# A change to a kernel

A Trainium2 kernel in raw Bass for eight cores. Each change is traced through the code before it is run; then its result is given, and at the end why.

## The inputs

From the reference program:

~~~python
D_MODEL = 1024
BATCH = 1
SEQ = 1024
DEPTH = 2
DEC_BATCH = 1
DEC_SEQ = 64
PAST_LEN = 2048
CHUNK = 64
D_MIX = D_MODEL
ATTN_WIDTH = D_MIX // 2
RET_WIDTH = D_MIX - ATTN_WIDTH
N_HEADS = 8
HEAD_DIM = ATTN_WIDTH // N_HEADS
N_KV_HEADS = 2
KV_GROUP = N_HEADS // N_KV_HEADS
KV_WIDTH = N_KV_HEADS * HEAD_DIM
IDX_HEADS = 8
IDX_DIM = 64
TOPK_MAX = 256
Q_BLOCK = 128
RET_HEADS = 4
RET_DK = RET_WIDTH // RET_HEADS
RET_DV = RET_WIDTH // RET_HEADS
PLE_DIM = 256
RMS_EPS = 1e-6
NEG_INF = -1e30
ATTN_SCALE = HEAD_DIM ** -0.5
IDX_SCALE = IDX_DIM ** -0.5
IDX_HEAD_SCALE = IDX_HEADS ** -0.5
ROPE_BASE = 10000.0
SPLIT_SIZES = (ATTN_WIDTH, KV_WIDTH, KV_WIDTH, ATTN_WIDTH,
               IDX_HEADS * IDX_DIM, IDX_DIM, IDX_HEADS,
               RET_HEADS * RET_DK, RET_HEADS * RET_DK, RET_HEADS * RET_DV, RET_WIDTH)
D_IN = sum(SPLIT_SIZES)
kernel_name = "hybrid_dsa_retention_stream_step"
_drawn_inputs = setup_inputs
def setup_inputs(seed: int = 0) -> dict:
    key = jax.random.key(seed)
    ks = jax.random.split(key, 20)
    f32 = jnp.float32
    nrm = lambda k, shape, s: jax.random.normal(k, shape, f32) * s
    return {
        "x_prompt": nrm(ks[0], (BATCH, SEQ, D_MODEL), 1.0),
        "x_sample": nrm(ks[1], (DEC_BATCH, DEC_SEQ, D_MODEL), 1.0),
        "cache_k": nrm(ks[2], (DEPTH, DEC_BATCH, PAST_LEN, N_KV_HEADS, HEAD_DIM), 1.0),
        "cache_v": nrm(ks[3], (DEPTH, DEC_BATCH, PAST_LEN, N_KV_HEADS, HEAD_DIM), 1.0),
        "cache_k_idx": nrm(ks[4], (DEPTH, DEC_BATCH, PAST_LEN, IDX_DIM), 1.0),
        "state_ret": nrm(ks[5], (DEPTH, DEC_BATCH, RET_HEADS, RET_DK, RET_DV), 0.5),
        "p_prompt": nrm(ks[6], (DEPTH, BATCH, SEQ, PLE_DIM), 1.0),
        "p_sample": nrm(ks[7], (DEPTH, DEC_BATCH, DEC_SEQ, PLE_DIM), 1.0),
        "w_in": nrm(ks[8], (DEPTH, D_MODEL, D_IN), D_MODEL ** -0.5),
        "w_out": nrm(ks[9], (DEPTH, D_MIX, D_MODEL), D_MIX ** -0.5),
        "norm_g": 1.0 + nrm(ks[10], (DEPTH, D_MODEL), 0.05),
        "q_norm_g": 1.0 + nrm(ks[11], (DEPTH, HEAD_DIM), 0.05),
        "k_norm_g": 1.0 + nrm(ks[12], (DEPTH, HEAD_DIM), 0.05),
        "ret_norm_g": 1.0 + nrm(ks[13], (DEPTH, RET_WIDTH), 0.05),
        "ple_proj": nrm(ks[14], (DEPTH, PLE_DIM, D_MODEL), PLE_DIM ** -0.5),
        "ple_gate": nrm(ks[15], (DEPTH, D_MODEL, D_MODEL), D_MODEL ** -0.5),
        "ple_norm_g": 1.0 + nrm(ks[16], (DEPTH, D_MODEL), 0.05),
    }
def setup_inputs(seed=0):
    import zlib
    import numpy as np
    out = dict(_drawn_inputs(seed))
    spreads = {}
    factors = {'q_norm_g': 8.0, 'ple_norm_g': 4.689}
    for name, (base, spread) in spreads.items():
        noise = np.random.default_rng([zlib.crc32(name.encode()), seed]).standard_normal(out[name].shape)
        drawn = base * np.exp(spread * noise) if base else spread * noise
        out[name] = __import__('jax').numpy.asarray(drawn.astype(out[name].dtype))
    for name, factor in factors.items():
        out[name] = (out[name] * factor).astype(out[name].dtype)
    return out
~~~

## The kernel

This version passes the check below. Parts that the changes do not touch are left out, as marked.

~~~python
from contextlib import ExitStack
import concourse.bass as bass
from concourse import mybir
D = 1024
SEQ, DEC, PAST = 1024, 64, 2048
DEPTH = 2
HEADS, KV, HD = 8, 2, 64
IH = 8
RH, RD = 4, 128
PLE = 256
TOPK = 256
CHUNK = 64
EPS = 1e-6
P = 128
SAMPLE = SEQ // P
TILES = SAMPLE + 1
KT = D // P
# ... lines 18 to 20 left out
H_SCALE, W_SCALE = 16.0, 64.0
# ... lines 22 to 26 left out
AQ, AK, AG, IQ, IK = 0, 512, 768, 1280, 1792
RQ, RK, RV, RG = 1864, 2376, 2888, 3400
KVI = 2 * KV * HD + HD + IH
# ... lines 30 to 34 left out
ROLES = [
# ... lines 36 to 52 left out
        self.filled, self.freed, self.n, self.ap = filled, freed, n, ap
class Ring:
    def __init__(self, aps, sems):
        self.aps, self.sems, self.count = aps, sems, 0
    def next(self):
        i, n = self.count % len(self.aps), self.count // len(self.aps)
        self.count += 1
        return Use(self.sems[i][0], self.sems[i][1], n, self.aps[i])
def heads(ap, n, w):
    return ap.rearrange("p (h d) -> p h d", h=n, d=w)
def build(nc, I, O):
    role = nc.values_load(I["role"][0:1, 0:1], min_val=0, max_val=CORES - 1,
                          skip_runtime_bounds_check_because="the host gives each core its number")
    with ExitStack() as shared:
# ... lines 67 to 71 left out
        PS = shared.enter_context(nc.psum_tensor("PS", [P, 8 * 512], mybir.dt.float32))
# ... lines 73 to 87 left out
        def roles(n):
            core, tiles, own = ROLES[n]
# ... lines 90 to 97 left out
def program(nc, I, O, core, tiles, own_last, PS, lasting, sets, spills):
# ... lines 99 to 101 left out
    bank = [PS[:, 512 * i:512 * i + 512] for i in range(8)]
# ... lines 103 to 105 left out
        def landed(layer, j, n=None):
# ... lines 107 to 110 left out
    n_all = len(tiles)
# ... lines 112 to 115 left out
    def y_landed(layer, j, n=None):
# ... lines 117 to 121 left out
    SCORE_AT, at = {}, 0
# ... lines 123 to 129 left out
    with ExitStack() as ctx:
# ... lines 131 to 135 left out
        SC = sb("SC", [P, max(SCORES, 2 * P + KT * KVI)])
        KIT = sb("KIT", [P, 2 * (PAST + DEC) if sampled else 3 * SEQ])
# ... lines 138 to 143 left out
        U = sb("U", [P, 13312])
# ... lines 145 to 152 left out
        ST = sb("ST", [P, RH, RD])
        wi = sb("wi", [P, n_all, IH])
        wi_pair = sb("wi_pair", [P, IH // 2])
        st = sb("st", [P, 160])
# ... lines 157 to 162 left out
        half = sb("half", [P, 16])
# ... lines 164 to 191 left out
        def weight(layer, c):
            slot = (SLOT_OF_SAMPLE if sampled else SLOT_OF)[layer + c // CHUNKS][c % CHUNKS]
            if slot is None:
                late = SC[:, 2 * P:2 * P + KT * KVI].bitcast(f16)
                return late.rearrange("p (x k n) -> p x k n", x=2, k=KT)
# ... lines 197 to 209 stand in the diff
                stage = staging[n % len(staging)]
                if c == "V":
# ... lines 212 to 231 left out
            def load(sp, n):
                c, k = pieces[n]
                stage, _, _, _ = parts(n)
                if n >= len(staging):
                    before = n - len(staging)
                    name, count = split_to(before + 1)[pool_has(before)]
                    sp.wait_ge(S(name), count)
# ... lines 239 to 247 left out
                sp.dma_start(stage, src).then_inc(s_stage[n % len(staging)], 16)
            def high(act, n):
                stage, hi, _, gain = parts(n)
                act.wait_ge(s_stage[n % len(staging)], 16 * (n // len(staging) + 1))
                nc.scalar.activation(hi, stage, ACT.Copy, scale=gain).then_inc(S("whi"), 1)
            def low(dve, n):
# ... lines 254 to 258 left out
            def low_pool(pool, n):
                if not pool_has(n):
                    return
# ... lines 262 to 268 stand in the diff
            return place[t] * P
        def projection(layer, b, t, c, r, ks=range(KT)):
            w, here, slot = KVI if c == 0 else 512, slice(column(t), column(t) + r), weight(layer, c)
            for k in ks:
                for x, y in ((0, 0), (0, 1), (1, 0)):
                    last = nc.tensor.matmul(b.ap[0:r, 0:w], H16[:, x, k, here], slot[:, y, k, 0:w],
                                            start=k == 0 and x + y == 0, stop=k == KT - 1 and x == 1)
            return last
# ... lines 277 to 286 left out
        def hidden_low(dve, b, t, k0, scale, n, r, apart=False):
            dve.wait_ge(S("hhi"), n + 1)
            for x, y, src in of_bank(b, r, apart):
                last = nc.vector.scalar_tensor_tensor(H16[:, 1, k0 + x:k0 + y, column(t):column(t) + r], src, scale,
                                                      H16[:, 0, k0 + x:k0 + y, column(t):column(t) + r], ALU.mult, ALU.subtract)
            last.then_inc(b.freed, 1)
# ... lines 293 to 303 left out
        for layer in range(DEPTH):
            run_layer = (layer, tiles if layer == 0 else own_last)
            own = run_layer[1]
# ... lines 307 to 314 left out
            solo = gated and n_own == 1
# ... lines 316 to 323 left out
            if not gated:
                S, ring_sems, s_stage = use_set(0)
                Hs = scratch([1024] * 6 + [512] * 4 + [KVI] * 3 + [P] * 7 + [2 * P] * 3)
                HS, HN, JUNK = Hs[0:3], Hs[3:5], Hs[5]
                KVS, KN, KI2, KSQ, KD = Hs[10:13], Hs[13:16], Hs[16:19], Hs[19], Hs[20:23]
                first_pieces = KT if layer == 0 else 0
                load_piece, high, low, low_pool, split_to, n_pieces = splitter(layer, loads[0], Hs[6:10] + [U[:, 12288:12800]],
                                                                           shared_from=None if n_all == 1 else first_pieces)
# ... lines 332 to 337 left out
                rA, rT = Ring(bank[0:2], ring_sems[0:2]), Ring(bank[2:5], ring_sems[2:5])
# ... lines 339 to 360 left out
                with nc.Block() as block:
                    @block.sync
                    def _(sp):
# ... lines 364 to 375 left out
                        first = share(0)[:5]
# ... lines 377 to 418 left out
                                    hidden_high(act, use["T", i, j], tiles[i], 4 * j, H_SCALE, P)
# ... lines 420 to 511 left out
                                    hidden_low(dve, use["T", i, j], tiles[i], 4 * j, H_SCALE, 2 * i + j, P)
# ... lines 513 to 608 left out
            else:
                S, ring_sems, s_stage = use_set(0)
                Hs = scratch([1024] * 7 + [P] * 4 + [512] * 3 + [KVI] * 3 + [40] + [P] * 3 + [2 * P] * 3)
                HS, HN, TH, JUNK = Hs[0:3], Hs[3:5], Hs[5], Hs[6]
                KN, KSQ, stages = Hs[7:10], Hs[10], Hs[11:14] + [U[:, 12288 + 512 * j:12800 + 512 * j] for j in range(2)]
# ... lines 614 to 616 left out
                load_piece, high, low, low_pool, split_to, n_pieces = splitter(layer, loads[0], stages, shared_from=0)
# ... lines 618 to 625 left out
                rA, rT, rG = Ring(bank[1:2], ring_sems[1:2]), Ring(bank[2:5], ring_sems[2:5]), Ring(bank[5:8], ring_sems[5:8])
# ... lines 627 to 643 left out
                with nc.Block() as block:
# ... lines 645 to 729 left out
                    def _(pool):
                        for s in range(n_all + 2):
                            if s >= 2:
# ... lines 733 to 741 left out
                                nc.gpsimd.tensor_scalar(wi[:, gate_order[u]], src[:, 2 * P + HD:KVI], IH ** -0.5, 0.0, ALU.mult, ALU.add).then_inc(S("vki"), 1)
                                pool.wait_ge(S("ksq"), 2 * u + 2)
                                k2 = KSS[:, 2 * u:2 * u + 2]
                                nc.gpsimd.tensor_scalar(k2, k2, 1.0 / HD, EPS, ALU.mult, ALU.add).then_inc(S("krs"), 1)
                                pool.wait_ge(S("krs"), 2 * u + 1)
                                nc.gpsimd.tensor_tensor(KRS[:, 2 * u:2 * u + 2], k2, half[:, 0:2], ALU.pow).then_inc(S("krs"), 1)
                            if s < n_all:
                                pool.wait_ge(S("ss"), s + 1)
                                nc.gpsimd.tensor_scalar(SS[:, s:s + 1], SS[:, s:s + 1], 1.0 / D, EPS, ALU.mult, ALU.add).then_inc(S("pchain"), 1)
                                pool.wait_ge(S("pchain"), s + 1)
                                nc.gpsimd.tensor_tensor(RS[:, s:s + 1], SS[:, s:s + 1], half[:, 0:1], ALU.pow).then_inc(S("rs"), 1)
# ... lines 753 to 755 left out
                    def _(dve):
                        def gated_half(s, j):
# ... lines 758 to 761 left out
                            nc.vector.scalar_tensor_tensor(TH[:, x], TH[:, x], 1.0, PG[s % 2][:, x], ALU.add, ALU.mult).then_inc(S("gth"), 1)
                            dve.wait_ge(S("gth"), 2 * s + j + 1)
# ... lines 764 to 770 stand in the diff
                                dve.wait_ge(S("khi"), u + 1)
                                nc.vector.scalar_tensor_tensor(KI16[1][:, c0:c0 + P], b.ap[:, P:2 * P], I_SCALE, KI16[0][:, c0:c0 + P], ALU.mult, ALU.subtract)
# ... lines 773 to 775 left out
                            if 2 <= s <= n_all + 1:
# ... lines 777 to 796 left out
                                for x in range(2):
                                    last = nc.vector.tensor_copy(KD[u % 3].rearrange("p (g x d) -> p g x d", g=2, x=2)[:, :, x], kn)
# ... lines 799 to 807 stand in the diff
                                if s >= 2:
                                    b = use["T", s - 2, 1]
                                    dve.wait_ge(b.filled, b.n + 1)
                                nc.vector.tensor_scalar(HN[s % 2], HS[s % 3], RS[:, s:s + 1], None, ALU.mult).then_inc(S("hn"), 1)
# ... lines 812 to 814 left out
                    def _(pe):
                        def gate(s, j):
# ... lines 817 to 819 left out
                            projection(0, b, at(s), 10 + j, P).then_inc(b.filled, 1)
# ... lines 821 to 830 left out
                        def keys_and_values(u):
# ... lines 832 to 835 left out
                            if u == 0:
                                for split, count in split_to(KT):
                                    pe.wait_ge(S(split), count)
                            if b.n:
                                pe.wait_ge(b.freed, b.n)
                            projection(layer, b, at(u), 0, P).then_inc(b.filled, 1)
# ... lines 842 to 851 left out
                        for s in range(n_all + 1):
# ... lines 853 to 858 left out
                            elif s:
                                b = first_use(1, 0)
                                projection(layer, b, searched[0], 1, P).then_inc(b.filled, 1)
                            if s >= 1:
# ... lines 863 to 868 stand in the diff
            PREFIX = KIT[:, LMAX // 2:LMAX].bitcast(f16)
            SIGNS = KIT[:, LMAX // 2:LMAX].bitcast(bf16)
# ... lines 871 to 881 left out
            def count_signs(act, first, last, source):
                for n in range(first, last):
# ... lines 884 to 888 left out
                    nc.scalar.activation(SIGNS[:, 0:length(t)], source(k), ACT.Sign, bias=bound(k),
                                         accum_out=tally(k)).then_inc(S("tally"), 1)
# ... lines 891 to 898 left out
            def search_ranks(dve):
                s = S("sc")
                for j, t in enumerate(searched):
                    if j:
                        dve.wait_ge(s, j)
                    nc.vector.tensor_scalar(MARKS[:, 0:length(t)], tile_scores(j), 0.0, -float(TOPK), ALU.is_ge, ALU.add,
                                            accum_out=lost[:, j:j + 1]).then_inc(s, 1)
# ... lines 906 to 959 left out
            def selection(dve, t, marks, prefix, n, k):
# ... lines 961 to 970 left out
                elif k == 1:
                    nc.vector.tensor_scalar(marks, z, th, -float(TOPK), ALU.is_gt, ALU.add, accum_out=lost[:, j:j + 1]).then_inc(s, 1)
# ... lines 973 to 984 left out
            if solo:
                t, last_tile = own[0], n_all - 1
                B, sems_b, _ = use_set(1)
                S, sems_c, s_stage = use_set(2)
                X, T2, XR = U[:, 0:1024], U[:, 1024:2048], [U[:, 2048:3072], U[:, 3072:4096]]
                RVB, RGB, QRT, KRT, INB = [U[:, 4096:4608], U[:, 4608:5120]], U[:, 5120:5632], U[:, 5632:6144], U[:, 6144:6656], U[:, 6656:7168]
                REL = [U[:, 5120:6144], U[:, 6144:7168]]
                M1, AT, QT, GT, TANH = (U[:, at:at + 512] for at in (7168, 7680, 8192, 8704, 9216))
                IQB, IQT, QT = AT.bitcast(f16), GT.bitcast(f16), QT.bitcast(f16)
                PIN, PIN16 = U[:, 9728:9984], U[:, 9984:10240].bitcast(f16).rearrange("p (x n) -> p x n", x=2)
                stages = [U[:, 10624 + 512 * j:11136 + 512 * j] for j in range(5)]
                ident16 = U[:, 13184:13248].bitcast(f16)
                SQ, QF, QN = SC[:, 0:512], SC[:, 512:1024], SC[:, 1024:1536].bitcast(f16)
# ... lines 998 to 1004 stand in the diff
                score = SC[:, SCORE_AT[t]:SCORE_AT[t] + L]
                key_groups = [range(a, min(a + 4, n_all)) for a in range(0, n_all, 4)]
                n_groups = len(key_groups)
                logits = lambda h: KIT[:, SEQ * (h % 3):SEQ * (h % 3) + L]
                def parts_of_query(x):
                    where = lambda g: QN.rearrange("r (h x d) -> r h x d", h=HEADS, x=2)[:, 4 * g:4 * g + 4, x ^ g]
# ... lines 1011 to 1017 stand in the diff
                    ready_at[c] = len(piece_of)
                chunk_of = {"aq": 2, "ag": 3, "rq": 4, "rg": 7, "gate0": 10, "gate1": 11}
                chunk_of.update({f"rk{i}": 5 for i in range(n_all)})
                chunk_of.update({f"rv{i}": 6 for i in range(n_all)})
                slot_user = {7: "aq", 8: "ag", 9: "rq", 10: f"rk{last_tile}", 11: f"rv{last_tile}"}
                order = []
                rounds_done, pieces_done = 0, 0
                def rounds_to(n):
                    nonlocal rounds_done
                    while rounds_done < min(n, BITS):
# ... lines 1028 to 1031 left out
                        if rounds_done == BITS:
                            order.append(("FOUND",))
                def pieces_to(n):
                    nonlocal pieces_done
# ... lines 1036 to 1048 stand in the diff
                atoms, following = [], {}
                def after(n, *steps):
# ... lines 1051 to 1060 stand in the diff
                        atoms[-1].append(("DEC", i))
                    elif name[:2] == "rv":
                        atoms[-1].append(("RVC", i))
                        if i < last_tile:
# ... lines 1065 to 1074 left out
                    elif name == "rq":
                        atoms[-1].append(("DEC", "q"))
                        after(4, ("TQ",))
                        after(5, ("TQC",))
# ... lines 1079 to 1093 stand in the diff
                    nonlocal used_atoms
                    if used_atoms < len(atoms):
# ... lines 1096 to 1104 stand in the diff
                    if used_atoms > SEARCHED:
                        k = SELECT * (used_atoms - SEARCHED - 1) // (CHOSEN - SEARCHED)
                        order += [("SEL", x) for x in range(k, SELECT * (used_atoms - SEARCHED) // (CHOSEN - SEARCHED))]
                for h in range(3):
                    order.append(("QK", h))
# ... lines 1110 to 1118 stand in the diff
                            order.extend(late)
                            late.clear()
                        order.append(("P", e, k))
                        ahead += 1
                        if k == n_groups - 1 and e + 3 < HEADS:
                            order.append(("QK", e + 3))
                            late.append(("EXP", e + 3))
# ... lines 1126 to 1150 stand in the diff
                    elif kind == "REL":
                        use[what] = rR.next()
                    elif kind == "QK":
                        use[what] = rQ.next()
                    elif kind in ("U", "INNER", "O"):
# ... lines 1156 to 1162 stand in the diff
                with nc.Block() as block:
                    @block.sync
                    def _(sp):
# ... lines 1166 to 1172 left out
                        for what in order:
                            if what[0] == "W" and what[1] + 5 < n_pieces:
                                load_piece(sp, what[1] + 5)
                            elif what[0] == "XIN":
                                sp.wait_ge(B("rot"), 5 * (n_all + 1))
                                sp.dma_start(HR, y_tile(t)).then_inc(S("h_in0"), 16)
                            elif what == ("ST", last_tile):
                                sp.wait_ge(B("state"), n_all + 1)
                                sp.dma_start(O["new_state_ret_prompt"][layer, 0].rearrange("h d e -> d h e"), ST[:]).then_inc(s_state_out, 16)
                            elif what[0] == "GATED":
                                x = slice(512 * what[1], 512 * what[1] + 512)
                                sp.wait_ge(S("gp"), what[1] + 1)
                                sp.dma_start(y_tile(t)[:, x], HR[:, x]).then_inc(y_landed(layer, what[1])[0], 16)
# ... lines 1186 to 1189 left out
                    def _(act):
# ... lines 1191 to 1199 left out
                        for what in order:
# ... lines 1201 to 1230 left out
                            elif kind == "ROUND":
# ... lines 1232 to 1238 left out
                                nc.scalar.activation(SIGNS[:, 0:L], word_halves(t, 1) if n < HIGH_BITS else score, ACT.Sign, bias=bound(0),
                                                     accum_out=tally(0)).then_inc(B("tally"), 1)
# ... lines 1241 to 1260 left out
                            elif kind == "TQC":
                                act.wait_ge(B("scored"), IH)
# ... lines 1263 to 1265 left out
                            elif kind == "OSQ":
                                w = use["O",]
                                act.wait_ge(w.filled, w.n + 1)
                                nc.scalar.activation(M1, w.ap, ACT.Square).then_inc(B("sq"), 1)
                            elif kind == "MTRC":
                                hidden_high(act, use["MTR",], t, 4, RETAINED, P)
# ... lines 1272 to 1279 stand in the diff
                            elif kind == "EXP":
                                h = what[1]
                                act.wait_ge(S("max"), h + 1)
                                nc.scalar.activation(logits(h), logits(h), ACT.Exp, bias=NM[:, h % 4:h % 4 + 1], accum_out=DEN[:, h:h + 1]).then_inc(S("prob"), 1)
                            elif kind == "P":
                                m, w = nth_group[what[1:]], len(key_groups[what[2]]) * P
                                act.wait_ge(b.filled, b.n + 1)
                                if m >= 3:
                                    act.wait_ge(S("used"), m - 2)
# ... lines 1289 to 1300 stand in the diff
                                x = 512 * what[1]
                                act.wait_ge(b.filled, b.n + 1)
                                nc.scalar.activation(TH[:, x:x + 512], b.ap, ACT.Tanh, scale=0.5 * UNIT).then_inc(b.freed, 1)
                    @block.gpsimd
                    def _(pool):
# ... lines 1306 to 1317 left out
                        for what in order:
# ... lines 1319 to 1329 left out
                            elif kind == "QSS":
                                pool.wait_ge(S("qss"), 1)
                                nc.gpsimd.tensor_scalar(QSS, QSS, 1.0 / HD, EPS / UNIT ** 2, ALU.mult, ALU.add).then_inc(S("qrs"), 1)
                                pool.wait_ge(S("qrs"), 1)
                                nc.gpsimd.tensor_tensor(QRS, QSS, half[:, 0:8], ALU.pow).then_inc(S("qrs"), 1)
                            elif kind == "MSS":
                                pool.wait_ge(B("mss"), 1)
                                nc.gpsimd.tensor_scalar(MSS, MSS, 1.0 / RD, EPS, ALU.mult, ALU.add).then_inc(B("mrs"), 1)
                                pool.wait_ge(B("mrs"), 1)
# ... lines 1339 to 1347 stand in the diff
                        nc.vector.tensor_copy(ident16, ident[:]).then_inc(B("both"), 1)
                        nc.vector.memset(ST[:], 0.0).then_inc(B("state"), 1)
                        nth_hidden = {"MTRC": 0, "MTC": 1, "TC": 2}
                        for what in order:
# ... lines 1352 to 1354 left out
                            elif kind == "IQ":
                                w = use["iq"]
                                dve.wait_ge(B("qhi"), 1)
                                nc.vector.scalar_tensor_tensor(index_part(1), heads(w.ap, IH, HD), UNIT * I_SCALE, index_part(0), ALU.mult, ALU.subtract).then_inc(w.freed, 1)
                            elif kind == "QSS":
                                dve.wait_ge(S("sq"), 1)
                                nc.vector.tensor_reduce(QSS, heads(SQ, 8, HD), AX.X, ALU.add).then_inc(S("qss"), 1)
                            elif kind == "QF":
                                w = use["aq"]
                                dve.wait_ge(S("qrs"), 2)
                                nc.vector.tensor_tensor(heads(QF, HEADS, HD), heads(w.ap, HEADS, HD), QRS.unsqueeze(2).to_broadcast([P, HEADS, HD]), ALU.mult).then_inc(w.freed, 1)
# ... lines 1366 to 1453 left out
                            elif kind == "QK":
# ... lines 1455 to 1460 left out
                                nc.vector.tensor_tensor_reduce(out=logits(h), in0=b.ap[:, 0:L], in1=score, scale=HD ** -0.5 / (Q_SCALE * K_SCALE), scalar=-3e38,
                                                               op0=ALU.add, op1=ALU.max, accum_out=mx).then_inc(b.freed, 1)
                                dve.wait_ge(b.freed, b.n + 1)
                                nc.vector.tensor_scalar(NM[:, h % 4:h % 4 + 1], mx, -1.0, None, ALU.mult).then_inc(S("max"), 1)
# ... lines 1465 to 1468 left out
                            elif kind == "MIX":
                                w = use["o"]
                                dve.wait_ge(S("prob"), HEADS)
                                nc.vector.reciprocal(RDEN, DEN).then_inc(S("rden"), 1)
                                dve.wait_ge(S("rden"), 1)
                                dve.wait_ge(S("used"), len(pairs))
                                nc.vector.tensor_tensor(heads(AT, 8, HD), heads(w.ap, 8, HD), RDEN.unsqueeze(2).to_broadcast([P, 8, HD]), ALU.mult).then_inc(w.freed, 1)
# ... lines 1476 to 1479 left out
                            elif kind == "ADD":
                                x = slice(512 * what[1], 512 * what[1] + 512)
                                w = use["OUT", what[1]]
                                if what[1] == 0:
                                    dve.wait_ge(S("h_in0"), 16)
# ... lines 1485 to 1492 stand in the diff
                                j = what[1]
                                x = slice(512 * j, 512 * j + 512)
                                w, v = use["GATE", j], use["PP", j]
                                dve.wait_ge(v.freed, v.n + 1)
                                dve.wait_ge(w.freed, w.n + 1)
                                nc.vector.scalar_tensor_tensor(TH[:, x], TH[:, x], 1.0, PP[:, x], ALU.add, ALU.mult).then_inc(S("gth"), 1)
                                dve.wait_ge(S("gth"), j + 1)
                                nc.vector.scalar_tensor_tensor(HR[:, x], TH[:, x], 0.5, HR[:, x], ALU.mult, ALU.add).then_inc(S("gp"), 1)
                    @block.tensor
                    def _(pe):
# ... lines 1503 to 1505 left out
                        def weights_of(c):
                            if c in ready_at:
                                for split, count in split_to(ready_at[c]):
                                    pe.wait_ge(S(split), count)
# ... lines 1510 to 1527 left out
                        for what in order:
# ... lines 1529 to 1594 left out
                            elif kind == "MTR":
                                pe.wait_ge(B("m1"), 1)
                                transposed(b, M1, ident[:])
                            elif kind == "PP":
                                weights_of("PLE")
                                pe.wait_ge(S("part_lo"), 2)
                                free(b)
                                x = 512 * what[1]
                                for k in range(2):
                                    for p, w in ((0, 0), (0, 1), (1, 0)):
                                        last = nc.tensor.matmul(b.ap, PIN16[:, p, k * P:k * P + P], WP16[:, w, k, x:x + 512],
                                                                start=k + p + w == 0, stop=k == 1 and p == 1)
# ... lines 1607 to 1637 left out
                            elif kind == "V":
# ... lines 1639 to 1641 left out
                                for j, kt in enumerate(key_groups[n]):
                                    for x, y in ((0, 0), (0, 1), (1, 0)):
                                        last = nc.tensor.matmul(o.ap[:, h * HD:h * HD + HD], PT[m % 3][:, 512 * x + j * P:512 * x + j * P + P],
                                                                V16[:, kt, y, HD * (h // 4):HD * (h // 4) + HD],
                                                                start=kt == 0 and x + y == 0, stop=x == 1 and kt == last_tile)
                                last.then_inc(S("used"), 1)
                            elif kind == "MT":
# ... lines 1649 to 1655 stand in the diff
                                    for j in range(2):
                                        w = use["T", j]
                                        pe.wait_ge(w.freed, w.n + 1)
# ... lines 1659 to 1667 left out
            load_piece, high, low, low_pool, split_to, n_pieces = splitter(layer, loads[1], Q2[7:11])
            IQB, IQT, REL = [q.bitcast(f16) for q in Q2[0:2]], [q.bitcast(f16) for q in [Q2[11]] + Q2[2:4]], Q2[4:7]
# ... lines 1670 to 1676 left out
            rA, rT = Ring(bank[0:1], ring_sems[0:1]), Ring(bank[1:2], ring_sems[1:2])
            rS = Ring([PS[:, 1024 * j:1024 * j + 1024] for j in range(1, 4)], ring_sems[2:5])
# ... lines 1679 to 1842 left out
            load_piece, high, low, low_pool, split_to, n_pieces = splitter(layer, loads[2], Q3[4:8])
            SQ, TH, QF = Q3[0], Q3[1], Q3[8]
            TOP = U[:, 10240:12288]
            QT, GT = [TOP[:, 512 * j:512 * j + 512].bitcast(f16) for j in range(2)], [TOP[:, 512 * j:512 * j + 512] for j in range(2, 4)]
            QN, QTS = [q.bitcast(f16) for q in Q3[2:4]], QT[0]
# ... lines 1848 to 1856 left out
            QSS, QRS = st[:, 0:16], st[:, 16:32]
            rA, rT, _ = rings()
# ... lines 1859 to 2029 left out
            RVB, RGB, QRT, KRT, INB, M1 = Q4[4:6], Q4[6:8], Q4[8], Q4[9], Q4[10], Q4[11]
            SQ = M1
            TH = Q4[15]
            load_piece, high, low, low_pool, split_to, n_pieces = splitter(layer, loads[3], Q4[12:15])
            later = lambda i: range(n_pieces * i // n_all, n_pieces * (i + 1) // n_all) if i < n_all else ()
            MSS, MRS = st[:, 0:4], st[:, 4:8]
# ... lines 2036 to 2038 left out
            rA, rT, _ = rings()
# ... lines 2040 to 2069 left out
            with nc.Block() as block:
# ... lines 2071 to 2086 left out
                def _(act):
                    low_half = lambda k: tile_scores(NV + k)
                    def count(i, slot):
# ... lines 2090 to 2132 left out
                            hidden_high(act, use["MT", u], tiles[u], 4, 0.5 * UNIT * H_SCALE, rows(tiles[u]))
# ... lines 2134 to 2243 left out
                            hidden_low(dve, use["MT", u], tiles[u], 4, 0.5 * UNIT * H_SCALE, nth_own[u], rows(tiles[u]))
# ... lines 2245 to 2321 left out
            PT, AT = [q.bitcast(f16) for q in Q5[0:3]], Q5[3]
            G = GT
            HR, HN, TH, PIN = Q5[4:6], Q5[6], Q5[7], Q5[8]
            PIN16 = Q5[9].bitcast(f16).rearrange("p (x n) -> p x n", x=2)
            marks5, prefix5 = Q5[10].bitcast(bf16), Q5[11].bitcast(f16)
            PP = Q5[15]
            load_piece, high, low, low_pool, split_to, n_pieces = splitter(layer, loads[4], Q5[12:15] + [U[:, 12288 + 512 * j:12800 + 512 * j] for j in range(2)], shared_from=0, every=1 if deferred else 2)
# ... lines 2329 to 2332 left out
            _, rT, rS = rings()
# ... lines 2334 to 2363 left out
            order, late, made = [], [], []
# ... lines 2365 to 2626 left out
                            nc.gpsimd.tensor_scalar(NSS[0:r, u:u + 1], NSS[0:r, u:u + 1], 1.0 / D, EPS, ALU.mult, ALU.add).then_inc(S("nrs"), 1)
                            pool.wait_ge(S("nrs"), 2 * u + 1)
                            nc.gpsimd.tensor_tensor(NRS[0:r, u:u + 1], NSS[0:r, u:u + 1], half[0:r, 0:1], ALU.pow).then_inc(S("nrs"), 1)
# ... lines 2630 to 2637 left out
                            w = use["P", last, len(groups(ORDER[work[last][0]])) - 1]
# ... lines 2639 to 2697 left out
                            nc.vector.tensor_scalar(HN[0:r], hr, NRS[0:r, u:u + 1], None, ALU.mult).then_inc(S("nhn"), 1)
# ... lines 2699 to 2849 left out
    half = RD // 2
# ... lines 2851 to 2913 left out
~~~

## The check

Each version is built for the chip and then run in the instruction-level simulator with its race detector on. The run must end, and the outputs must be finite and agree with the reference within bounds. A version can fail by a data race, a semaphore race, a deadlock, NaN or inf, wrong values, a read of memory that it has not written, or a refusal by the build. The simulator fills memory that was never written with NaN and refuses most reads of bytes that still belong to an earlier tile.

## Change 1, to the kernel above

~~~diff
--- before.py
+++ after.py
@@ -197,13 +197,15 @@
             return W16[:, :, slot]
         def first_use(which, i):
             return Use(sets[which][f"filled{i}"], sets[which][f"freed{i}"], 0, bank[i])
-        def splitter(layer, chunks, staging, shared_from=None, every=2):
+        def splitter(layer, chunks, staging, shared_from=None, every=2, all_from=None):
             pieces = [(c, k) for c in chunks for k in range(PAST // 512 if c in ("V", "K", "I", "PLE") else KT)]
             shared_from = len(pieces) if shared_from is None else shared_from
             def pool_has(n):
-                return n >= shared_from and (n - shared_from) % every == 0
+                return n >= shared_from and (n - shared_from) % every == 0 or all_from is not None and n >= all_from
+            def of_pool_to(n):
+                return sum(pool_has(k) for k in range(n))
             def split_to(n):
-                of_pool = (max(n - shared_from, 0) + every - 1) // every
+                of_pool = of_pool_to(n)
                 return [("wlo", n - of_pool), ("wlo_pool", of_pool)] if of_pool else [("wlo", n)]
             def parts(n):
                 c, k = pieces[n]
@@ -262,7 +264,7 @@
                 stage, hi, lo, gain = parts(n)
                 pool.wait_ge(S("whi"), n + 1)
                 nc.gpsimd.tensor_scalar(stage, stage, gain, 0.0, ALU.mult, ALU.add).then_inc(S("wscaled"), 1)
-                pool.wait_ge(S("wscaled"), (n - shared_from) // every + 1)
+                pool.wait_ge(S("wscaled"), of_pool_to(n) + 1)
                 nc.gpsimd.tensor_tensor(lo, stage, hi, ALU.subtract).then_inc(S("wlo_pool"), 1)
             return load, high, low, low_pool, split_to, len(pieces)
         def column(t):
@@ -764,7 +766,12 @@
                             nc.vector.scalar_tensor_tensor(HS[s % 3][:, x], TH[:, x], 0.5, HS[s % 3][:, x], ALU.mult, ALU.add).then_inc(S("gp"), 1)
                         for j in range(2):
                             dve.wait_ge(*y_landed(0, j))
+                        def halves_of(u):
+                            for j in range(2):
+                                hidden_low(dve, use["T", u, j], at(u), 4 * j, H_SCALE, 2 * u + j, P)
                         for s in range(n_all + 3):
+                            if s == n_all:
+                                halves_of(s - 1)
                             if s >= 3:
                                 u = s - 3
                                 b, c0 = use["kT", u], gate_order[u] * P
@@ -799,9 +806,8 @@
                                 last.then_inc(S("twice"), 1)
                             if s < n_all:
                                 gated_half(s, 0)
-                            if 1 <= s <= n_all:
-                                for j in range(2):
-                                    hidden_low(dve, use["T", s - 1, j], at(s - 1), 4 * j, H_SCALE, 2 * (s - 1) + j, P)
+                            if 1 <= s < n_all:
+                                halves_of(s - 1)
                             if s < n_all:
                                 gated_half(s, 1)
                                 dve.wait_ge(S("rs"), s + 1)
@@ -863,6 +869,12 @@
                                 keys_and_values(s - 1)
                             if s >= 2:
                                 keys(s - 2)
+                        if solo:
+                            w, b = use["kvi", n_all - 1], first_use(1, 1)
+                            pe.wait_ge(w.freed, w.n + 1)
+                            for split, count in split_to(n_pieces):
+                                pe.wait_ge(S(split), count)
+                            projection(layer, b, own[0], 2, P).then_inc(b.filled, 1)
                         keys(n_all - 1)
             LMAX = max(length(t) for t in searched)
             MARKS = KIT[:, 0:LMAX // 2].bitcast(bf16)
@@ -998,7 +1010,7 @@
                 PT = [SC[:, 512 * j:512 * j + 512].bitcast(f16) for j in range(3)]
                 HR, PP, HN, TH = X, T2, XR[0], XR[1]
                 QSS, QRS, MSS, MRS = st[:, 66:74], st[:, 74:82], st[:, 82:86], st[:, 86:90]
-                DEN, RDEN, MX, NM, NSS, NRS = st[:, 0:8], st[:, 16:24], st[:, 32:36], st[:, 44:48], st[:, 48:49], st[:, 57:58]
+                DEN, RDEN, MX, NM, NSS, NRS = st[:, 0:8], st[:, 16:24], st[:, 32:36], st[:, 44:48], st[:, 48:50], st[:, 57:58]
                 MIXED = 0.5 * UNIT * H_SCALE / (P_SCALE * V_SCALE)
                 RETAINED = 0.5 * UNIT * H_SCALE
                 L = length(t)
@@ -1011,7 +1023,7 @@
                     return [(where(g), heads(QF, HEADS, HD)[:, 4 * g:4 * g + 4]) for g in range(KV)]
                 index_part = lambda x: IQB.rearrange("p (h x d) -> p h x d", h=IH, x=2)[:, :, x]
                 later_loads = [3, 4, 7, 8, "PLE", 9, 10, 11]
-                load_piece, high, low, low_pool, split_to, n_pieces = splitter(layer, later_loads, stages, shared_from=0, every=2)
+                load_piece, high, low, low_pool, split_to, n_pieces = splitter(layer, later_loads, stages, shared_from=0, every=2, all_from=6 * KT - 4)
                 piece_of, ready_at = [], {}
                 for c in later_loads:
                     piece_of += [c] * (4 if c == "PLE" else KT)
@@ -1036,13 +1048,13 @@
                     while pieces_done < min(n, n_pieces):
                         order.append(("W", pieces_done))
                         pieces_done += 1
-                order += [("PJ", "aq", q) for q in range(4)]
-                order += [("IQ",), ("IQT",), ("IQC",), ("QSQ",), ("QSS",)]
-                beside = {1: [("QF",)], 2: [("QHI",)], 3: [("QLO",)], 4: [("DEC", 0), ("QT",)], 5: [("QTC",)]}
+                order += [("IQ",), ("PJ", "rk0", 0), ("PJ", "rk0", 1), ("IQT",), ("IQC",), ("QSQ",), ("QSS",)]
+                first = [("rk0", 2), ("rk0", 3)] + [("rv0", q) for q in range(4)] + [("rk1", 0), ("rk1", 1)]
+                beside = {1: [("QF",)], 2: [("QHI",), ("DEC", 0)], 3: [("QLO",)], 4: [("QT",)], 5: [("QTC",), ("RVC", 0)]}
                 for h in range(IH):
-                    order += [("REL", h), ("PJ", "rk0" if h < 4 else "rv0", h % 4)] + beside.get(h, [])
+                    order += [("REL", h), ("PJ", *first[h])] + beside.get(h, [])
                     pieces_to(h)
-                order += [("RVC", 0), ("EDGE",), ("RANKS",), ("SIGNS",)]
+                order += [("EDGE",), ("RANKS",), ("SIGNS",)]
                 names = []
                 for i in range(1, n_all):
                     names += [f"rk{i}", f"rv{i}"] + {1: ["ag"], 2: ["rq"], last_tile: ["rg"]}.get(i, [])
@@ -1051,10 +1063,10 @@
                     following.setdefault(len(atoms) - 1 + n, []).extend(steps)
                 def atom(*steps):
                     atoms.append(list(steps) + following.pop(len(atoms), []))
-                following[1] = [("U", 0)]
-                following[2] = [("ST", 0)]
+                following[0] = [("U", 0)]
+                following[1] = [("ST", 0)]
                 for name in names:
-                    for q in range(4):
+                    for q in range(2 if name == "rk1" else 0, 4):
                         atom(("PJ", name, q))
                     i = int(name[2:] or 0)
                     if name[:2] == "rk":
@@ -1079,15 +1091,15 @@
                     elif name == "rg":
                         atoms[-1].append(("RGT",))
                         after(1, ("RGM",))
-                atom(("O",), ("OSQ",), ("MSS",), ("PP", 0))
-                atom(("PP", 1), ("M1",))
-                atom(("U", last_tile))
-                atom(("MTR",), ("MTRC",), ("ST", last_tile))
+                atom(("O",), ("OSQ",), ("MSS",))
+                atom(("M1",), ("U", last_tile))
+                atom(("ST", last_tile), ("MTR",), ("MTRC",))
                 for e in range(2):
                     for j in range(2):
                         atom(("OUT", j, e))
                 assert not following
-                SEARCHED, CHOSEN = len(atoms) * 52 // 76, len(atoms) * 57 // 76
+                KEPT = 3
+                SEARCHED, CHOSEN = len(atoms) * 50 // 73, len(atoms) * 58 // 73
                 OWN_DONE = max(CHOSEN, next(n for n, steps in enumerate(atoms) if ("PJ", f"rv{last_tile}", 3) in steps) + 1)
                 used_atoms = 0
                 def next_atom():
@@ -1096,9 +1108,9 @@
                         order.extend(atoms[used_atoms])
                         used_atoms += 1
                         if used_atoms <= CHOSEN:
-                            pieces_to(IH + (ready_at["PLE"] - IH) * used_atoms // CHOSEN)
+                            pieces_to(IH + (ready_at[9] - IH) * used_atoms // CHOSEN)
                         elif used_atoms > OWN_DONE:
-                            pieces_to(ready_at["PLE"] + (n_pieces - ready_at["PLE"]) * (used_atoms - OWN_DONE) // (len(atoms) - OWN_DONE))
+                            pieces_to(ready_at[9] + (n_pieces - ready_at[9]) * (used_atoms - OWN_DONE) // (len(atoms) - KEPT - OWN_DONE))
                 while used_atoms < CHOSEN:
                     next_atom()
                     rounds_to(BITS * used_atoms // SEARCHED)
@@ -1110,9 +1122,11 @@
                     next_atom()
                     order.append(("EXP", h))
                 pairs = [(h, n) for h in range(HEADS) for n in range(n_groups)]
-                left = len(atoms) - used_atoms - 2
+                left = len(atoms) - used_atoms - KEPT
                 ahead, late = 0, []
                 for m, (h, n) in enumerate(pairs):
+                    order.extend(late)
+                    late.clear()
                     while ahead < min(m + 3, len(pairs)):
                         e, k = pairs[ahead]
                         if ("EXP", e) in late:
@@ -1126,25 +1140,29 @@
                     order.append(("V", h, n))
                     for _ in range(left * (m + 1) // len(pairs) - left * m // len(pairs)):
                         next_atom()
-                    if len(late) > 1:
-                        order.append(late.pop(0))
+                pieces_to(n_pieces)
                 order += [("MIX",)]
-                while used_atoms < len(atoms):
+                while used_atoms < len(atoms) - 1:
                     next_atom()
-                pieces_to(n_pieces)
-                order += [("MT",), ("MTC",)]
-                order += [("OUT", 0, 2), ("OUT", 0, 3), ("ADD", 0), ("OUT", 1, 2), ("OUT", 1, 3), ("ADD", 1), ("NORM",)]
-                order += [("T", 0), ("TC", 0), ("T", 1), ("TC", 1)]
+                order += [("MT",)]
+                next_atom()
+                order += [("MTC",)]
+                order += [("OUT", 0, 2), ("OUT", 0, 3), ("ADD", 0), ("SQUARE", 0), ("OUT", 1, 2), ("OUT", 1, 3), ("ADD", 1), ("SQUARE", 1), ("NORM",)]
+                order += [("PP", 0), ("PP", 1), ("T", 0), ("TC", 0), ("T", 1), ("TC", 1), ("PPC", 0), ("PPC", 1)]
                 order += [("GATE", 0), ("GATED", 0), ("GATE", 1), ("GATED", 1)]
                 rA, rT = Ring(bank[0:2], sems_b[0:2]), Ring(bank[2:4], sems_b[2:4])
                 rR = Ring([PS[:, 2048:3072], PS[:, 3072:4096]], sems_b[4:6])
                 rQ, rO, rU = Ring([PS[:, 2048:3072]], sems_c[4:5]), Ring(bank[6:7], sems_c[6:7]), Ring(bank[7:8], sems_c[7:8])
-                use, decays = {"iq": rA.next()}, {}
+                use, decays = {"iq": rA.next(), "aq": rA.next()}, {}
                 for what in order:
                     kind = what[0]
                     if kind == "PJ" and what[2] == 0:
-                        use[what[1]] = rA.next()
-                    elif kind in ("OUT", "GATE", "PP") and what[2:] in ((), (0,)):
+                        use[what[1]] = (rT if what[1] == "rk0" else rA).next()
+                    elif kind == "PP":
+                        use[what] = (rU, rO)[what[1]].next()
+                    elif kind == "MIX":
+                        use["o"] = rO.next()
+                    elif kind in ("OUT", "GATE") and what[2:] in ((), (0,)):
                         use[what[:2]] = rA.next()
                     elif kind in ("IQT", "QT", "TQ", "TK", "P", "MTR", "MT", "T"):
                         use[what] = rT.next()
@@ -1156,7 +1174,6 @@
                         use[what] = rU.next()
                     elif kind == "DEC":
                         decays[what[1]] = len(decays)
-                use["o"] = rO.next()
                 nth_group = {pair: m for m, pair in enumerate(pairs)}
                 rel_scale = HD ** -0.5 / I_SCALE ** 2
                 rotated = lambda i: 5 * (decays[i] + 1)
@@ -1272,8 +1289,9 @@
                             elif kind == "PIN":
                                 act.wait_ge(S("p_in"), 16)
                                 nc.scalar.activation(PIN16[:, 0], PIN, ACT.Copy, scale=H_SCALE).then_inc(S("part_hi"), 1)
-                            elif kind == "PP":
+                            elif kind == "PPC":
                                 x = 512 * what[1]
+                                b = use["PP", what[1]]
                                 act.wait_ge(b.filled, b.n + 1)
                                 act.wait_ge(B("rot"), 5 * (n_all + 1))
                                 nc.scalar.activation(PP[:, x:x + 512], b.ap, ACT.Copy, scale=UNIT).then_inc(b.freed, 1)
@@ -1289,12 +1307,14 @@
                                 nc.scalar.activation(PT[m % 3][:, 0:w], b.ap[:, 0:w], ACT.Copy, scale=P_SCALE).then_inc(S("phi"), 1)
                             elif kind == "MTC":
                                 hidden_high(act, use["MT",], t, 0, MIXED, P)
-                            elif kind == "NORM":
-                                w = use["OUT", 1]
+                            elif kind == "SQUARE":
+                                j = what[1]
+                                x = slice(512 * j, 512 * j + 512)
+                                w = use["OUT", j]
                                 act.wait_ge(w.freed, w.n + 1)
                                 w = use["U", last_tile]
                                 act.wait_ge(w.filled, w.n + 1)
-                                nc.scalar.activation(TH, HR, ACT.Square, accum_out=NSS).then_inc(S("nss"), 1)
+                                nc.scalar.activation(TH[:, x], HR[:, x], ACT.Square, accum_out=NSS[:, j:j + 1]).then_inc(S("nss"), 1)
                             elif kind == "TC":
                                 hidden_high(act, use["T", what[1]], t, 4 * what[1], H_SCALE, P)
                             elif kind == "GATE":
@@ -1339,9 +1359,12 @@
                                 nc.gpsimd.tensor_tensor(MRS, MSS, half[:, 0:4], ALU.pow).then_inc(B("mrs"), 1)
                             elif kind == "NORM":
                                 pool.wait_ge(S("nss"), 1)
-                                nc.gpsimd.tensor_scalar(NSS, NSS, 1.0 / D, EPS, ALU.mult, ALU.add).then_inc(S("nrs"), 1)
+                                nc.gpsimd.tensor_scalar(NSS[:, 0:1], NSS[:, 0:1], 1.0 / D, EPS, ALU.mult, ALU.add).then_inc(S("nrs"), 1)
+                                pool.wait_ge(S("nss"), 2)
                                 pool.wait_ge(S("nrs"), 1)
-                                nc.gpsimd.tensor_tensor(NRS, NSS, half[:, 0:1], ALU.pow).then_inc(S("nrs"), 1)
+                                nc.gpsimd.tensor_scalar(NSS[:, 1:2], NSS[:, 1:2], 1.0 / D, NSS[:, 0:1], ALU.mult, ALU.add).then_inc(S("nrs"), 1)
+                                pool.wait_ge(S("nrs"), 2)
+                                nc.gpsimd.tensor_tensor(NRS, NSS[:, 1:2], half[:, 0:1], ALU.pow).then_inc(S("nrs"), 1)
                     @block.vector
                     def _(dve):
                         state = ST[:].rearrange("p h e -> p (h e)")
@@ -1485,8 +1508,10 @@
                                 dve.wait_ge(w.filled, w.n + 1)
                                 nc.vector.scalar_tensor_tensor(HR[:, x], w.ap, UNIT, HR[:, x], ALU.mult, ALU.add).then_inc(w.freed, 1)
                             elif kind == "NORM":
-                                dve.wait_ge(S("nrs"), 2)
-                                nc.vector.tensor_scalar(HN, HR, NRS, None, ALU.mult).then_inc(S("nhn"), 1)
+                                dve.wait_ge(S("nrs"), 3)
+                                for j in range(2):
+                                    x = slice(512 * j, 512 * j + 512)
+                                    nc.vector.tensor_scalar(HN[:, x], HR[:, x], NRS, None, ALU.mult).then_inc(S("nhn"), 1)
                             elif kind == "TC":
                                 hidden_low(dve, use["T", what[1]], t, 4 * what[1], H_SCALE, 2 + what[1], P)
                             elif kind == "GATED":
@@ -1649,7 +1674,7 @@
                                 pe.wait_ge(S("mix"), 1)
                                 transposed(b, AT, ident[:])
                             elif kind == "T":
-                                pe.wait_ge(S("nhn"), 1)
+                                pe.wait_ge(S("nhn"), what[1] + 1)
                                 transposed(b, HN[:, 512 * what[1]:512 * what[1] + 512], ident[:])
                             elif kind == "GATE":
                                 if what[1] == 0:
~~~

### Trace

1. Hunks, in order.
- `splitter`: `all_from`, `of_pool_to`; the counts of `wlo`, `wlo_pool`, `wscaled`.
- Gated vector block: `halves_of(n_all - 1)` moves to the front of trip s = n_all.
- Gated tensor block: for `solo`, chunk 2 is projected into bank 1 with set 1's filled1.
- `NSS` becomes st[:, 48:50]; `all_from=6 * KT - 4`.
- `order`: "aq" pieces go; "rk0" moves to `rT`; "DEC 0", "RVC 0" and two "rk1" pieces come earlier; `following` shifts by one.
- Tail atoms, `KEPT`, weight pacing and the `late` flush.
- "PP" moves to banks 7 and 6 (`rU`, `rO`) and is copied by "PPC"; "SQUARE" is split by halves; "NORM" on GpSimd and Vector and "T" follow it.

2. Splitter counts. With every=2, shared_from=0 and no `all_from`, `of_pool_to(5)` counts 0, 2, 4, which is 3; the old formula gives (5+1)//2 = 3. In the solo part there are 8*4 + 4 + 8*3 = 60 pieces. `ready_at["PLE"]` is 36, `ready_at[9]` is 44, and `all_from` is 44. Pool piece 44 has 22 pool pieces before it and waits for wscaled 23; piece 45 waits for 24. `split_to(60)` gives wlo 22 and wlo_pool 38. The staging wait `split_to(before + 1)[pool_has(before)]` picks the matching name. Counts agree.

3. `halves_of`. Can waiting for T(n_all-1) before kT(n_all-3) close a cycle? HN(n_all-1) is written in Vector trip n_all-1, so the transpose has its input. The printed `rT` has three banks. If each full step takes two T uses and one kT, as the ring size suggests, T(n_all-1, j) reuses the bank of T(n_all-2, j), freed in trip n_all-1. The use assignment and ScalarE's step order are left out, so this rests on that reading. Each pair's `hidden_low` still runs exactly once: trips 1..n_all-1 for u = 0..n_all-2, and the front of trip n_all for the last.

4. The early "aq" projection. Bank 1 belonged to kvi: `rA = Ring(bank[1:2]...)`. The new code waits `pe.wait_ge(w.freed, w.n + 1)` on the last kvi use. The PE then waits for all pieces before `keys(n_all - 1)`. Could Vector lower a piece only after kT(n_all-1)? That read is at s = n_all+2. The GpSimd loop is `range(n_all + 2)`, so any pieces shared out by the same steps end by s = n_all+1. No cycle appears. In the solo part iq takes bank 0 and aq bank 1, both n = 0 of set 1, the same device as `first_use(1, 0)`. "QF" frees bank 1 once.

5. Rings at the start of `order`. `rA`: iq bank 0, aq bank 1, rv0 bank 0 n=1 (after "IQ"), rk1 bank 1 n=1 (after "QF" at h=1; rk1 starts at h=6). `rT`: rk0 bank 2, IQT bank 3, QT bank 2 n=1. QT at h=4 needs rk0 freed, presumably by "DEC 0" at h=2, whose last piece is at h=1. Each wait points backwards in `order`.

6. "U 0" on bank 7, which REL also occupied through `PS[:, 3072:4096]`. `rU` has its own semaphores, so n=0 gives no ring wait. Formerly "RVC 0" came after REL 7; now it follows REL 5. Was REL 7's read ordered before U 0 only through RVC? U's waits and the engine of RVC are left out. The printed code elsewhere guards REL overlays explicitly, as `act.wait_ge(B("scored"), IH)` in "TQC". This stays an open risk, not a finding; the PE order puts REL 7, rk1 piece 1 and rk1 piece 2 before U 0.

7. Atoms. The divisor 73 fits n_all = 8: 2 + 4 + 4 + 8 + 4 + 32 + 12 = 66, plus 3, plus 4 is 73. Then SEARCHED is 50, CHOSEN 58, and rv7's last piece is atom 61, so OWN_DONE is 62. `following[0]` is popped by the first atom and `following[1]` by the second; "ST 0" precedes the appended "DEC 1". "RGM" lands in atom 66, before "M1" in 67. U last waits for O's bank, which "M1" can release earlier in the same atom. `assert not following` holds for the printed steps.

8. Pacing. Up to CHOSEN, pieces reach 8 + 36*u//58: at u = 6 that is 11, above the 8 that "ag" needs; at u = 18, 19, above the 16 for "rq"; at 58, 44. Chunk 9's first piece 36 comes at about u = 47, after "rq" ended at atom 21, so its `slot_user` is done. Chunks 10 and 11 start after u = 62, when rk7 and rv7 are projected. At u = 70 the formula gives 44 + 16*8//8 = 60. OUT atoms 69 to 72 need chunks 8 and 9, already emitted.

9. Flush of `late`. With two groups per head, m=0 emits P0, P1, QK 3, P2, V0; m=1 begins with EXP 3. EXP waits for max 4, from the earlier QK 3. EXP 7 is queued at pair 9 and flushed next trip, so none is lost.

10. "PP". `use["o"]` is made at "MIX", `rO` n=0; PP 1 is n=1 and waits for MIX's `w.freed` increment. PP 0 follows U last on `rU`, which "ST" last consumes. ScalarE reads `use["PP", j]` after its filled, and "GATED" waits `v.freed, v.n + 1`. The PE issues PP 0, PP 1 without needing PPC between them, as the banks differ. No cycle.

11. Norm. SQUARE j waits for OUT j's freed, which ADD j raises, then squares HR's half into TH's half. U last's filled is awaited before TH (XR[1]) is written, and HN (XR[0]) follows through nss and nrs. GpSimd: nss 1, then NSS0 = s0/D + EPS; nss 2 and nrs 1, then NSS1 = s1/D + NSS0; nrs 2, then the power; nrs 3. Both increments of nss come from ScalarE, whose queue is strict FIFO by the Trainium skill's TensorE page. The second operation's [P, 1] scalar is SBUF on the same partitions, behind a semaphore. Column 49 meets none of the printed DEN, RDEN, MX, NM, NRS, QSS, QRS, MSS or MRS columns.

12. "T". Vector raises nhn once per half, and `pe.wait_ge(S("nhn"), what[1] + 1)` matches half 0 with 1 and half 1 with 2. TH is next written by "GATE", after ScalarE's wait for its `filled`, whose matmuls follow nhn and so nss 2; no other engine reads the squares. HR's halves are complete before NRS exists, since nss 2 follows ADD 1.

13. Weighing. No printed line fails. The riskiest accesses are U 0's write of bank 7 after the earlier "RVC 0", a possible bank race whose waits are unseen, and the new bank 1 projection, which `pe.wait_ge(w.freed, w.n + 1)` closes. The counts, rings and norm chain agree, so a pass is the forecast, with a data race the main alternative.

Verdict before the run: it passes the check (chance of passing: 63 in 100).

### Result

The version deadlocked.

~~~text
DeadlockException: Deadlock detected!
simulate(): machine quiescent with 7 timeline(s) still parked — deadlock:
  Core 0: ACT waits for PE, PE waits for PL, PL waits for ACT.
  The program has branches, so an instruction said to be still to come may never run.
  Core 0: ACT is stuck at I-11812 (EventSemaphore, just before kernel.py:1297): c_filled6 (Sem207) is 1 and must be >= 2. PE I-21965 (Matmult, kernel.py:276) would add 1, but comes 3596 instructions after I-13634, where PE is stuck; 17 more instructions would add to it.
  Core 0: PE is stuck at I-13634 (EventSemaphore, just after kernel.py:1539): barrier_Pool_Activation_PE_DVE_SP_release (Sem97) is 0 and must be >= 1. PL I-13641 (EventSemaphore) would add 4, but comes 1 instruction after I-13640, where PL is stuck; 44 more instructions would add to it.
  Core 0: PL is stuck at I-13640 (EventSemaphore, just after kernel.py:1367): barrier_Pool_Activation_PE_DVE_SP_gather (Sem96) is 1 and must be >= 4. ACT I-13631 (Drain, just after kernel.py:1323) would add 1, but comes 5 instructions after I-11812, where ACT is stuck; 178 more instructions would add to it.
  Core 0: DVE is stuck at I-12487 (TensorScalarPtr, kernel.py:1523): b_freed0 (Sem169) is 11 and must be >= 12. ACT I-11815 (Activation, kernel.py:1323) would add 1, but comes 2 instructions after I-11812, where ACT is stuck; 98 more instructions would add to it.
  ... the rest is left out
~~~

## Trying a fix

ACT is parked before line 1297, the copy of "PPC": `c_filled6` is 1 and must be at least 2. `rO` is bank 6 with `sems_c[6:7]`. "MIX" takes its use 0 and `use["PP", 1]` its use 1, so `act.wait_ge(b.filled, b.n + 1)` asks for 2. The "V" matmuls into `use["o"]` raise only `S("used")`, never `filled`, so the single count is very likely PP 1's own. PE has already reached the closing barrier. The line `use[what] = (rU, rO)[what[1]].next()` set this off; step 10 counted only `freed`, which "MIX" does raise. DVE and PL wait behind ACT. The repair needs a threshold of 1 for PP 1. Changing the wait leaves `S("used")` and its readers alone, unlike moving the last "V" increment. PP 0 keeps its threshold.

~~~diff
--- before.py
+++ after.py
@@ -1293,5 +1293,5 @@
                                 x = 512 * what[1]
                                 b = use["PP", what[1]]
-                                act.wait_ge(b.filled, b.n + 1)
+                                act.wait_ge(b.filled, b.n + 1 - what[1])
                                 act.wait_ge(B("rot"), 5 * (n_all + 1))
                                 nc.scalar.activation(PP[:, x:x + 512], b.ap, ACT.Copy, scale=UNIT).then_inc(b.freed, 1)
~~~

PPC 1 now waits for 1, a count that only PP 1 raises on bank 6, so its read still follows the matmuls. Its `freed` increment is the second after "MIX", as "GATED" expects. PPC 0 is unchanged and has passed. ACT can then run "GATE", release DVE and reach the barrier. The remaining risk is a fault hidden behind the stop. Chance of passing: 77 in 100.

The patched version passed the check.

The run confirms the count: with a threshold of 1 for PP 1 the block ends and the outputs agree; the patched version was not run on a chip. The patch cures the fault, adds no order and gives up no part of the change. The offset `- what[1]` holds only while "o" is the one earlier use of `rO` that raises no `filled`. The PP branch's own increment stands in a left-out line, inferred from the message.

## Why change 1 failed

The rule is the code's own counting: a wait for `b.n + 1` on `filled` assumes that each earlier use of the ring raised it once. Before the change "o" was the only use of `rO` and no printed line waits for its `filled`, while PP shared `rA`. The count falls short on any schedule, so a chip would hang too (not run); the Trainium skill's page on debugging hangs names unsatisfiable semaphore waits as a cause.

The trace in hindsight. Step 10 went wrong. It set down "`rO` n=0; PP 1 is n=1" and then "ScalarE reads `use["PP", j]` after its filled", ending in "No cycle". It checked only freed for the earlier use. Counting 0 from "o" plus 1 from PP 1 against the required 2 would have given the deadlock. Step 13's "No printed line fails" and "The counts, rings and norm chain agree" repeat the slip.

The recounts in steps 2, 7 and 8 (60 pieces, 73 atoms, 11, 19 and 60) hold. Step 6's open risk, U 0 on bank 7 after the earlier "RVC 0", is not a second fault that the check found: the patched version leaves that order alone and passed. What orders that access on a chip is not settled by the pass.

To carry over. When a change puts a new use on a ring, count both filled and freed increments of every earlier use, since one of them may signal completion on another semaphore and leave `n + 1` unreachable.
